# A change to a kernel

A Trainium2 kernel in Tile. Each change is traced through the code before it is run; then its result is given, and at the end why.

## The inputs

From the reference program:

~~~python
D_MODEL = 1024
BATCH = 1
SEQ = 256
DEPTH = 2
N_A_LAYERS = DEPTH // 2
N_B_LAYERS = DEPTH - N_A_LAYERS
D_FF = 2816
MACARON_WEIGHT = 0.5
D_RNN = D_MODEL
LRU_HEADS = 4
LRU_BLOCK = D_RNN // LRU_HEADS
CONV_WIDTH = 4
LRU_C = 8.0
N_HEADS = 8
HEAD_DIM = D_MODEL // N_HEADS
MOBA_BLOCK = 256
MOBA_TOPK = 3
Q_CHUNK = 16
N_BUCKETS = 32
MAX_DISTANCE = 128
RMS_EPS = 1e-6
kernel_name = "yoco_rglru_moba_macaron"
_drawn_inputs = setup_inputs
def setup_inputs(seed: int = 0) -> dict:
    key = jax.random.key(seed)
    ks = iter(jax.random.split(key, 64))
    def nrm(shape, scale):
        return jax.random.normal(next(ks), shape, jnp.float32) * scale
    def gain(shape):
        return 1.0 + nrm(shape, 0.05)
    d, f = D_MODEL, D_FF
    u = jax.random.uniform(next(ks), (N_A_LAYERS, D_RNN), jnp.float32, 0.9, 0.999)
    return {
        "x": nrm((BATCH, SEQ, d), 1.0),
        "ffn1_pre_g": gain((DEPTH, d)),
        "ffn1_post_g": gain((DEPTH, d)),
        "ffn1_w_gate": nrm((DEPTH, d, f), d ** -0.5),
        "ffn1_w_up": nrm((DEPTH, d, f), d ** -0.5),
        "ffn1_w_down": nrm((DEPTH, f, d), f ** -0.5),
        "ffn2_pre_g": gain((DEPTH, d)),
        "ffn2_post_g": gain((DEPTH, d)),
        "ffn2_w_gate": nrm((DEPTH, d, f), d ** -0.5),
        "ffn2_w_up": nrm((DEPTH, d, f), d ** -0.5),
        "ffn2_w_down": nrm((DEPTH, f, d), f ** -0.5),
        "mix_pre_g": gain((DEPTH, d)),
        "mix_post_g": gain((DEPTH, d)),
        "lru_w_in": nrm((N_A_LAYERS, d, 2 * D_RNN), d ** -0.5),
        "lru_b_in": nrm((N_A_LAYERS, 2 * D_RNN), 0.02),
        "lru_conv_w": nrm((N_A_LAYERS, CONV_WIDTH, D_RNN), CONV_WIDTH ** -0.5),
        "lru_conv_b": nrm((N_A_LAYERS, D_RNN), 0.02),
        "lru_w_r": nrm((N_A_LAYERS, LRU_HEADS, LRU_BLOCK, LRU_BLOCK), LRU_BLOCK ** -0.5),
        "lru_b_r": nrm((N_A_LAYERS, D_RNN), 0.02),
        "lru_w_i": nrm((N_A_LAYERS, LRU_HEADS, LRU_BLOCK, LRU_BLOCK), LRU_BLOCK ** -0.5),
        "lru_b_i": nrm((N_A_LAYERS, D_RNN), 0.02),
        "lru_lambda": jnp.log(u / (1.0 - u)),
        "lru_w_out": nrm((N_A_LAYERS, D_RNN, d), D_RNN ** -0.5),
        "lru_b_out": nrm((N_A_LAYERS, d), 0.02),
        "kv_norm_g": gain((d,)),
        "w_kv": nrm((d, 2 * N_HEADS * HEAD_DIM), d ** -0.5),
        "attn_w_q": nrm((N_B_LAYERS, d, N_HEADS * HEAD_DIM), d ** -0.5),
        "attn_w_o": nrm((N_B_LAYERS, N_HEADS * HEAD_DIM, d), (N_HEADS * HEAD_DIM) ** -0.5),
        "rel_bias": nrm((N_HEADS, N_BUCKETS), 0.5),
    }
def setup_inputs(seed=0):
    import zlib
    import numpy as np
    out = dict(_drawn_inputs(seed))
    spreads = {}
    factors = {'lru_b_r': 8.0, 'lru_b_i': 8.0}
    for name, (base, spread) in spreads.items():
        noise = np.random.default_rng([zlib.crc32(name.encode()), seed]).standard_normal(out[name].shape)
        drawn = base * np.exp(spread * noise) if base else spread * noise
        out[name] = __import__('jax').numpy.asarray(drawn.astype(out[name].dtype))
    for name, factor in factors.items():
        out[name] = (out[name] * factor).astype(out[name].dtype)
    return out
~~~

## The kernel

This version passes the check below.

~~~python
import math
from contextlib import ExitStack
import concourse.bass as bass
import concourse.tile as tile
from concourse import mybir
from concourse.masks import make_identity
from concourse._compat import with_exitstack
F32 = mybir.dt.float32
F32R = mybir.dt.float32r
BF16 = mybir.dt.bfloat16
AF = mybir.ActivationFunctionType
ALU = mybir.AluOpType
AX = mybir.AxisListType
P = 128
D = 1024
S = 256
NT = S // P
KD = D // P
FF = 2816
FC = 256
NFC = FF // FC
NH = 8
HD = 128
NB = 32
CW = 4
EPS = 1e-6
LRU_C = 8.0
WB = 512
NEG = -1.0e30
AHEAD = 4
WBUFS = 5
RBUFS = 3
KB1 = 12
KB2 = 8
class Prog:
    def __init__(self):
        self.steps = []
    def add(self, fn, *pieces):
        self.steps.append((fn, pieces))
    def run(self, prepare, ahead):
        order, seen = [], set()
        for _, pieces in self.steps:
            for p in pieces:
                if p not in seen:
                    seen.add(p)
                    order.append(p)
        at = {p: n for n, p in enumerate(order)}
        done = 0
        used = -1
        for fn, pieces in self.steps:
            for p in pieces:
                used = max(used, at[p])
            while done < len(order) and done <= used + ahead:
                prepare(order[done])
                done += 1
            fn()
@with_exitstack
def trunk_kernel(ctx, tc, t, out):
    nc = tc.nc
    cp = ctx.enter_context(tc.tile_pool(name="cp", bufs=1))
    wp = ctx.enter_context(tc.tile_pool(name="wp", bufs=WBUFS))
    ws = ctx.enter_context(tc.tile_pool(name="ws", bufs=2))
    ps = ctx.enter_context(tc.tile_pool(name="ps", bufs=2, space=bass.MemoryType.PSUM))
    prog = Prog()
    uid = [0]
    def nm(s):
        uid[0] += 1
        return f"{s}_{uid[0]}"
    def big(dtype=F32, shape=(P, D)):
        return ws.tile(list(shape), dtype, tag="big", name=nm("big"), bufs=11)
    def kb1(dtype=F32):
        return ws.tile([P, S], dtype, tag="kb1", name=nm("kb1"), bufs=KB1)
    def acc(tt):
        return ps.tile([P, D], F32, tag=f"acc{tt}", name=nm("acc"), bufs=1)
    def bank():
        return ps.tile([P, 512], F32, tag="bank", name=nm("bank"), bufs=2)
    def trb():
        return ps.tile([P, 512], F32, tag="trb", name=nm("trb"), bufs=2)
    def small(w=1):
        return ws.tile([P, w], F32, tag=f"small{w}", name=nm("small"), bufs=12)
    x0 = t["x"].rearrange("b s d -> (b s) d")
    x = []
    for tt in range(NT):
        xt = cp.tile([P, D], F32, tag=f"x{tt}", name=f"x{tt}")
        nc.sync.dma_start(xt, x0[tt * P:(tt + 1) * P, :])
        x.append(xt)
    ident = cp.tile([P, P], F32, tag="ident", name="ident")
    make_identity(nc, ident)
    mhalf = cp.tile([P, 1], F32, tag="mhalf", name="mhalf")
    nc.gpsimd.memset(mhalf, -0.5)
    rows = cp.tile([P, P], F32, tag="rows", name="rows")
    nc.vector.memset(rows, 0.0)
    lrow = cp.tile([P, P], F32, tag="lrow", name="lrow")
    nc.vector.memset(lrow, 0.0)
    col_of = {}
    at = 0
    for name, n in (("ffn1_pre_g", 16), ("mix_pre_g", 16), ("ffn2_pre_g", 16), ("kv_norm_g", 8),
                    ("lru_b_in", 16), ("lru_conv_w", 32), ("lru_conv_b", 8), ("lru_b_r", 8),
                    ("lru_b_i", 8)):
        a = t[name]
        if len(a.shape) == 1:
            src = a.rearrange("(k p) -> k p", p=P)
        elif len(a.shape) == 2:
            src = a.rearrange("l (k p) -> (l k) p", p=P)
        else:
            src = a.rearrange("l w (k p) -> (l w k) p", p=P)
        nc.scalar.dma_start(rows[at:at + n, :], src)
        col_of[name] = at
        at += n
    nc.scalar.dma_start(lrow[:KD, :], t["lru_lambda"].rearrange("l (k p) -> (l k) p", p=P))
    cols = cp.tile([P, 2, P], F32, tag="cols", name="cols")
    pc = trb()
    nc.tensor.transpose(pc[:, 0:P], rows, ident)
    nc.tensor.transpose(pc[:, P:2 * P], lrow, ident)
    nc.vector.tensor_copy(cols, pc[:, 0:2 * P].rearrange("p (a b) -> p a b", b=P))
    def col(name, i, n=1):
        c = col_of[name] + i
        return cols[:, 0, c:c + n]
    lam = cols[:, 1, 0:KD]
    sp = cp.tile([P, 6, KD], F32, tag="sp", name="sp")
    spp, spn = sp[:, 4, :], sp[:, 5, :]
    def lru_consts():
        e, z, z2, pl = sp[:, 0, :], sp[:, 1, :], sp[:, 2, :], sp[:, 3, :]
        nc.scalar.activation(e, lam, AF.Abs)
        nc.scalar.activation(e, e, AF.Exp, scale=-1.0)
        nc.vector.tensor_scalar(z, e, 2.0, None, op0=ALU.add)
        nc.vector.reciprocal(z, z)
        nc.vector.tensor_mul(z, e, z)
        nc.vector.tensor_mul(z2, z, z)
        nc.vector.memset(pl, 2.0 / 17.0)
        for c in (15, 13, 11, 9, 7, 5, 3, 1):
            nc.vector.tensor_mul(pl, pl, z2)
            nc.vector.tensor_scalar(pl, pl, 2.0 / c, None, op0=ALU.add)
        nc.vector.tensor_mul(pl, pl, z)
        nc.vector.tensor_scalar(z, lam, -1.0, 0.0, op0=ALU.mult, op1=ALU.max)
        nc.vector.tensor_add(pl, pl, z)
        nc.vector.tensor_scalar(spp, pl, LRU_C, None, op0=ALU.mult)
        nc.vector.tensor_scalar(spn, pl, -LRU_C, None, op0=ALU.mult)
    pieces = {}
    def prepare(key):
        kind = key[0]
        raw = wp.tile([P, 2048], F32, tag="raw", name=nm("raw"), bufs=RBUFS)
        if kind == "gu":
            _, gate, up, l, c, kh = key
            v = raw.rearrange("p (k g f) -> p k g f", k=4, g=2)
            for g, name in ((0, gate), (1, up)):
                src = t[name][l, kh * 512:(kh + 1) * 512, c * FC:(c + 1) * FC]
                nc.sync.dma_start(v[:, :, g, :], src.rearrange("(k p) f -> p k f", p=P))
        elif kind == "rows":
            _, name, l, k2 = key
            src = t[name][l, k2 * 256:(k2 + 1) * 256, :]
            nc.sync.dma_start(raw.rearrange("p (k f) -> p k f", k=2),
                              src.rearrange("(k p) f -> p k f", p=P))
        elif kind == "cols":
            _, name, l, c, kh = key
            a = t[name] if l is None else t[name][l]
            src = a[kh * 512:(kh + 1) * 512, c * WB:(c + 1) * WB]
            nc.sync.dma_start(raw.rearrange("p (k f) -> p k f", k=4),
                              src.rearrange("(k p) f -> p k f", p=P))
        else:
            _, name, l = key
            nc.sync.dma_start(raw.rearrange("p (k f) -> p k f", k=8),
                              t[name][l].rearrange("h (k p) j -> p (h k) j", p=P))
        hi = wp.tile([P, 2048], F32R, tag="whi", name=nm("whi"))
        lo = wp.tile([P, 2048], F32R, tag="wlo", name=nm("wlo"))
        nc.scalar.activation(hi, raw, AF.Copy)
        nc.vector.tensor_sub(lo, raw, hi.bitcast(F32))
        pieces[key] = (hi, lo)
    def mm3(o, a, b, start, stop):
        nc.tensor.matmul(o, a[0], b[0], start=start, stop=False)
        nc.tensor.matmul(o, a[0], b[1], start=False, stop=False)
        nc.tensor.matmul(o, a[1], b[0], start=False, stop=stop)
    def split(hi, lo, src):
        nc.scalar.activation(hi, src, AF.Copy)
        nc.vector.tensor_sub(lo, src, hi.bitcast(F32))
    def rstd_of(src, half):
        junk = ws.tile([P, D], BF16, tag="kb2", name=nm("junk"), bufs=KB2)
        ss, m, r = small(), small(), small()
        nc.scalar.activation(junk, src, AF.Square, accum_out=ss)
        f = 4.0 if half else 1.0
        nc.gpsimd.tensor_scalar(m, ss, f / D, f * EPS, op0=ALU.mult, op1=ALU.add)
        nc.gpsimd.tensor_tensor(r, m, mhalf, op=ALU.pow)
        return r
    def gain(name, l):
        g = ws.tile([P, D], F32, tag="gain", name=nm("gain"), bufs=2)
        a = t[name][l:l + 1, :]
        nc.sync.dma_start(g, a.broadcast_to([P, D]))
        return g
    def post(tt, src, g, half, split_out=None):
        r = rstd_of(src, half)
        for h in range(2):
            sl = slice(h * 512, (h + 1) * 512)
            y = ws.tile([P, 512], F32, tag="kb2", name=nm("y"), bufs=KB2)
            nc.vector.scalar_tensor_tensor(y, src[:, sl], r, g[:, sl], op0=ALU.mult, op1=ALU.mult)
            nc.vector.tensor_add(x[tt][:, sl], x[tt][:, sl], y)
            if split_out is not None:
                nc.sync.dma_start(split_out[:, sl], x[tt][:, sl])
    def pre(tt, name, i):
        hi, lo = big(F32R), big(F32R)
        for h in range(2):
            pt = trb()
            for k in range(4):
                kk = 4 * h + k
                nc.tensor.transpose(pt[:, k * P:(k + 1) * P], x[tt][:, kk * P:(kk + 1) * P], ident)
            xg = ws.tile([P, 512], F32, tag="kb2", name=nm("xg"), bufs=KB2)
            nc.vector.tensor_tensor(xg.rearrange("p (k s) -> p k s", k=4),
                                    pt.rearrange("p (k s) -> p k s", k=4),
                                    col(name, i * KD + 4 * h, 4).unsqueeze(2).to_broadcast([P, 4, P]),
                                    op=ALU.mult)
            sl = slice(h * 512, (h + 1) * 512)
            split(hi[:, sl], lo[:, sl], xg)
        r = rstd_of(x[tt], False)
        return (hi, lo), r
    def stat(a, k):
        return a[0][:, k * P:(k + 1) * P], a[1][:, k * P:(k + 1) * P]
    def ffn(which, l, pre_state, after):
        gate, up, down = (f"ffn{which}_w_{n}" for n in ("gate", "up", "down"))
        hT, psum_acc, gus, hid = {}, {}, {}, {}
        g = {}
        def load_gain():
            g[0] = gain(f"ffn{which}_post_g", l)
        prog.add(load_gain)
        def gu(c, tt):
            keys = [("gu", gate, up, l, c, kh) for kh in range(2)]
            def go():
                (xa, r) = pre_state[tt]
                b = bank()
                for kh in range(2):
                    w = pieces[keys[kh]]
                    wv = [a.rearrange("p (k f) -> p k f", k=4) for a in w]
                    for k in range(4):
                        mm3(b, stat(xa, 4 * kh + k), [a[:, k, :] for a in wv],
                            kh == 0 and k == 0, kh == 1 and k == 3)
                sl = ws.tile([P, FC], F32, tag="kb1", name=nm("sil"), bufs=KB1)
                hd = ws.tile([P, FC], F32, tag="kb1", name=nm("hid"), bufs=KB1)
                nc.scalar.activation(sl, b[:, 0:FC], AF.Silu, scale=r)
                nc.vector.scalar_tensor_tensor(hd, b[:, FC:], r, sl, op0=ALU.mult, op1=ALU.mult)
                hid[c, tt] = hd
            prog.add(go, *keys)
        def tr(c, tt):
            def go():
                pt = trb()
                hd = hid.pop((c, tt))
                for k in range(2):
                    nc.tensor.transpose(pt[:, k * P:(k + 1) * P], hd[:, k * P:(k + 1) * P], ident)
                hi = ws.tile([P, FC], F32R, tag="kb1", name=nm("hThi"), bufs=KB1)
                lo = ws.tile([P, FC], F32R, tag="kb1", name=nm("hTlo"), bufs=KB1)
                split(hi, lo, pt[:, 0:FC])
                hT[c, tt] = (hi, lo)
            prog.add(go)
        def dn(c, tt, ks=(0, 1)):
            key = ("rows", down, l, c)
            for k in ks:
                def go(k=k):
                    if c == 0 and k == 0:
                        psum_acc[tt] = acc(tt)
                    o = psum_acc[tt]
                    w = [a.rearrange("p (k f) -> p k f", k=2) for a in pieces[key]]
                    for h in range(2):
                        sl = slice(h * 512, (h + 1) * 512)
                        mm3(o[:, sl], stat(hT[c, tt], k), [a[:, k, sl] for a in w],
                            c == 0 and k == 0, c == NFC - 1 and k == 1)
                prog.add(go, key)
        L = NFC - 1
        order = [(0, 0), (1, 0), (0, 1), (1, 1)] + [(c, tt) for c in range(2, L) for tt in range(NT)]
        for n, u in enumerate(order):
            gu(*u)
            if n >= 1:
                tr(*order[n - 1])
            if n >= 2:
                dn(*order[n - 2])
        gu(L, 0)
        tr(L - 1, 1)
        dn(L - 1, 0, (0,))
        tr(L, 0)
        dn(L - 1, 0, (1,))
        dn(L, 0)
        prog.add(lambda: after(0, psum_acc[0], g[0]))
        gu(L, 1)
        dn(L - 1, 1, (0,))
        tr(L, 1)
        dn(L - 1, 1, (1,))
        dn(L, 1)
        prog.add(lambda: after(1, psum_acc[1], g[0]))
    def between(name, i, state, half=True):
        def after(tt, src, g):
            post(tt, src, g, half)
            state[tt] = pre(tt, name, i)
        return after
    def linear(name, l, c, tt, state, use):
        keys = [("cols", name, l, c, kh) for kh in range(2)]
        def go():
            xa, r = state[tt]
            b = bank()
            for kh in range(2):
                w = [a.rearrange("p (k f) -> p k f", k=4) for a in pieces[keys[kh]]]
                for k in range(4):
                    mm3(b, stat(xa, 4 * kh + k), [a[:, k, :] for a in w],
                        kh == 0 and k == 0, kh == 1 and k == 3)
            use(b, r)
        prog.add(go, *keys)
    def recurrent(l, state, after):
        st = {}
        def start():
            st["g"] = gain("mix_post_g", l)
            bo = ws.tile([P, D], F32, tag="gain", name=nm("bout"), bufs=2)
            nc.sync.dma_start(bo, t["lru_b_out"][l:l + 1, :].broadcast_to([P, D]))
            st["bo"] = bo
        prog.add(start)
        def proj(c, tt):
            def use(b, r):
                sb = ws.tile([P, WB], F32, tag="kb2", name=nm("psb"), bufs=KB2)
                nc.scalar.activation(sb, b, AF.Copy, scale=r)
                st["sb", c, tt] = sb
            linear("lru_w_in", l, c, tt, state, use)
        def turn(c):
            def go():
                st["pt", c] = []
                if c < 2:
                    xp = big(shape=(P, 4, S))
                    st["xp", c] = xp
                else:
                    st["ge", c] = big(shape=(P, 4, S))
                for b2 in range(2):
                    pt = trb().rearrange("p (c s) -> p c s", c=2)
                    for ci in range(2):
                        ct = 2 * b2 + ci
                        for tt in range(NT):
                            nc.tensor.transpose(pt[:, ci, tt * P:(tt + 1) * P],
                                                st["sb", c, tt][:, ct * P:(ct + 1) * P], ident)
                        bias = col("lru_b_in", 16 * l + 4 * c + ct)
                        if c < 2:
                            nc.scalar.activation(xp[:, ct, :], pt[:, ci, :], AF.Identity, bias=bias)
                        else:
                            nc.scalar.activation(st["ge", c][:, ct, :], pt[:, ci, :], AF.Gelu_apprx_tanh,
                                                 bias=bias)
            prog.add(go)
        def conv(c):
            def go():
                xp = st["xp", c]
                cv = big(shape=(P, 4, S))
                hi, lo = big(F32R, (P, 4, S)), big(F32R, (P, 4, S))
                for ct in range(4):
                    k = 4 * c + ct
                    wcol = [col("lru_conv_w", (l * CW + w) * KD + k) for w in range(CW)]
                    nc.scalar.activation(cv[:, ct, :], xp[:, ct, :], AF.Identity, scale=wcol[3],
                                         bias=col("lru_conv_b", l * KD + k))
                    for w in (2, 1, 0):
                        back = CW - 1 - w
                        nc.vector.scalar_tensor_tensor(cv[:, ct, back:], xp[:, ct, 0:S - back], wcol[w],
                                                       cv[:, ct, back:], op0=ALU.mult, op1=ALU.add)
                split(hi, lo, cv)
                st["cv", c], st["cvs", c] = cv, (hi, lo)
            prog.add(go)
        def gates(c):
            kr, ki = ("heads", "lru_w_r", l), ("heads", "lru_w_i", l)
            def go():
                rr, ii = big(shape=(P, 4, S)), big(shape=(P, 4, S))
                hi, lo = st["cvs", c]
                for hh in range(2):
                    h = 2 * c + hh
                    for jt in range(2):
                        b = bank().rearrange("p (g s) -> p g s", g=2)
                        for gi, key in ((0, kr), (1, ki)):
                            w = [a.rearrange("p (k f) -> p k f", k=8) for a in pieces[key]]
                            for kt in range(2):
                                mm3(b[:, gi, :], [a[:, 2 * h + kt, jt * P:(jt + 1) * P] for a in w],
                                    (hi[:, 2 * hh + kt, :], lo[:, 2 * hh + kt, :]), kt == 0, kt == 1)
                        ct = 2 * hh + jt
                        k = l * KD + 4 * c + ct
                        nc.scalar.activation(rr[:, ct, :], b[:, 0, :], AF.Sigmoid, bias=col("lru_b_r", k))
                        nc.scalar.activation(ii[:, ct, :], b[:, 1, :], AF.Sigmoid, bias=col("lru_b_i", k))
                st["r", c], st["i", c] = rr, ii
            prog.add(go, kr, ki)
        def scan(c):
            def go():
                rr, ii, cv = st["r", c], st["i", c], st["cv", c]
                th, a, u = big(shape=(P, 4, S)), big(shape=(P, 4, S)), ii
                nc.vector.tensor_mul(u, ii, cv)
                for ct in range(4):
                    k = 4 * c + ct
                    nc.scalar.activation(th[:, ct, :], rr[:, ct, :], AF.Tanh, scale=spp[:, k:k + 1])
                for ct in range(4):
                    k = 4 * c + ct
                    nc.scalar.activation(a[:, ct, :], rr[:, ct, :], AF.Exp, scale=spn[:, k:k + 1])
                a2 = rr
                nc.scalar.activation(a2, a, AF.Square)
                nc.vector.scalar_tensor_tensor(th, a2, 1.0, th, op0=ALU.add, op1=ALU.mult)
                nc.scalar.activation(th, th, AF.Sqrt)
                nc.vector.tensor_mul(u, u, th)
                h = cv
                for ct in range(4):
                    nc.vector.tensor_tensor_scan(h[:, ct, :], a[:, ct, :], u[:, ct, :], 0.0,
                                                 op0=ALU.mult, op1=ALU.add)
                st["h", c] = h
            prog.add(go)
        def gated(c):
            def go():
                h = st["h", c]
                hi, lo = big(F32R, (P, 4, S)), big(F32R, (P, 4, S))
                nc.vector.tensor_mul(h, h, st["ge", 2 + c])
                split(hi, lo, h)
                st["hs", c] = (hi, lo)
            prog.add(go)
        def o_proj(k, tt):
            key = ("rows", "lru_w_out", l, k // 2)
            def go():
                if k == 0:
                    st["acc", tt] = acc(tt)
                o = st["acc", tt]
                hi, lo = st["hs", k // 4]
                a = (hi[:, k % 4, tt * P:(tt + 1) * P], lo[:, k % 4, tt * P:(tt + 1) * P])
                w = [b.rearrange("p (k f) -> p k f", k=2) for b in pieces[key]]
                for h in range(2):
                    sl = slice(h * 512, (h + 1) * 512)
                    mm3(o[:, sl], a, [b[:, k % 2, sl] for b in w], k == 0, k == KD - 1)
            prog.add(go, key)
        def fin(tt):
            def go():
                m = big()
                nc.vector.tensor_add(m, st["acc", tt], st["bo"])
                after(tt, m, st["g"])
            prog.add(go)
        proj(0, 0)
        proj(0, 1)
        turn(0)
        proj(1, 0)
        conv(0)
        proj(1, 1)
        gates(0)
        turn(1)
        scan(0)
        proj(2, 0)
        conv(1)
        proj(2, 1)
        gates(1)
        turn(2)
        scan(1)
        proj(3, 0)
        gated(0)
        proj(3, 1)
        for k in range(2):
            for tt in range(NT):
                o_proj(k, tt)
        turn(3)
        for k in range(2, 4):
            for tt in range(NT):
                o_proj(k, tt)
        gated(1)
        for tt in range(NT):
            for k in range(4, 8):
                o_proj(k, tt)
            fin(tt)
    kvt = {}
    def shared_kv(state):
        def proj(c, tt):
            def use(b, r):
                if c < 2:
                    sb = ws.tile([P, WB], F32, tag="kb2", name=nm("psb"), bufs=KB2)
                    nc.scalar.activation(sb, b, AF.Copy, scale=r)
                    kvt["sb", c, tt] = sb
                else:
                    if (c, tt) == (2, 0):
                        kvt["v"] = [big() for _ in range(NT)]
                    sl = slice((c - 2) * WB, (c - 1) * WB)
                    nc.scalar.activation(kvt["v"][tt][:, sl], b, AF.Copy, scale=r)
            linear("w_kv", None, c, tt, state, use)
        def turn(c):
            def go():
                kt = big(shape=(P, 4, S))
                for b2 in range(2):
                    pt = trb().rearrange("p (c s) -> p c s", c=2)
                    for ci in range(2):
                        ct = 2 * b2 + ci
                        for tt in range(NT):
                            nc.tensor.transpose(pt[:, ci, tt * P:(tt + 1) * P],
                                                kvt["sb", c, tt][:, ct * P:(ct + 1) * P], ident)
                    nc.vector.tensor_copy(kt[:, 2 * b2:2 * b2 + 2, :], pt)
                kvt["k", c] = kt
            prog.add(go)
        proj(0, 0)
        proj(1, 0)
        proj(0, 1)
        proj(1, 1)
        turn(0)
        proj(2, 0)
        turn(1)
        proj(2, 1)
        proj(3, 0)
        proj(3, 1)
    tb = cp.tile([P, NH, S], F32, tag="tb", name="tb")
    def bias_tables():
        Y = 512
        oh = big(shape=(P, Y))
        nc.scalar.dma_start(oh[:NB, 0:Y], t["onehot"])
        rb = small(8)
        nc.scalar.dma_start(rb[:NB, 0:NH], t["rel_bias"].rearrange("h b -> b h"))
        b = bank()
        nc.tensor.matmul(b[:NH, :], rb[:NB, 0:NH], oh[:NB, 0:Y], start=True, stop=True)
        rr = big(shape=(P, Y))
        nc.vector.memset(rr[:NH, S:], NEG)
        nc.vector.tensor_copy(rr[:NH, 0:S], b[:NH, 0:S])
        dp = ctx.enter_context(tc.tile_pool(name="dp", bufs=1, space=bass.MemoryType.DRAM))
        scratch = dp.tile([NH, P, Y], F32, tag="skew", name="skew")
        nc.scalar.dma_start(scratch, rr[:NH, 0:Y].unsqueeze(1).to_broadcast([NH, P, Y]))
        src = bass.AP(tensor=scratch.tensor, offset=scratch.offset + 127,
                      ap=[[Y - 1, P], [P * Y, NH], [1, S]])
        nc.scalar.dma_start(tb, src)
    def attention(j, l, state, after):
        st = {}
        scale = HD ** -0.5
        def start():
            st["g"] = gain("mix_post_g", l)
        prog.add(start)
        def proj(c, tt):
            def use(b, r):
                sb = ws.tile([P, WB], F32, tag="kb2", name=nm("psb"), bufs=KB2)
                nc.scalar.activation(sb, b, AF.Copy, scale=r)
                st["sb", c, tt] = sb
            linear("attn_w_q", j, c, tt, state, use)
        def turn(c, b2):
            def go():
                pt = trb().rearrange("p (c s) -> p c s", c=2)
                for ci in range(2):
                    ct = 2 * b2 + ci
                    for tt in range(NT):
                        nc.tensor.transpose(pt[:, ci, tt * P:(tt + 1) * P],
                                            st["sb", c, tt][:, ct * P:(ct + 1) * P], ident)
                hi = ws.tile([P, 2, S], F32R, tag="kb2", name=nm("qhi"), bufs=KB2)
                lo = ws.tile([P, 2, S], F32R, tag="kb2", name=nm("qlo"), bufs=KB2)
                split(hi, lo, pt)
                st["q", 4 * c + 2 * b2] = (hi[:, 0, :], lo[:, 0, :])
                st["q", 4 * c + 2 * b2 + 1] = (hi[:, 1, :], lo[:, 1, :])
            prog.add(go)
        def scores(h, ti):
            def go():
                w = (ti + 1) * P
                b = bank()
                q = [a[:, ti * P:(ti + 1) * P] for a in st["q", h]]
                if ti == 0:
                    st["k", h] = kb1(F32R), kb1(F32R)
                    split(*st["k", h], kvt["k", h // 4][:, h % 4, :])
                kk = [a[:, 0:w] for a in st["k", h]]
                mm3(b[:, 0:w], q, kk, True, True)
                s = ws.tile([P, S], F32, tag="kb1", name=nm("s"), bufs=KB1)
                nc.vector.scalar_tensor_tensor(s[:, 0:w], b[:, 0:w], scale, tb[:, h, S - w:],
                                               op0=ALU.mult, op1=ALU.add)
                mx, sm, ri = small(), small(), small()
                nc.vector.tensor_reduce(mx, s[:, 0:w], axis=AX.X, op=ALU.max, negate=True)
                nc.scalar.activation(s[:, 0:w], s[:, 0:w], AF.Exp, bias=mx, accum_out=sm)
                nc.vector.reciprocal(ri, sm)
                nc.vector.tensor_scalar(s[:, 0:w], s[:, 0:w], ri, None, op0=ALU.mult)
                st["p", h, ti] = s
            prog.add(go)
        def mix(h):
            def go():
                pt = trb()
                p0, p1 = st["p", h, 0], st["p", h, 1]
                nc.tensor.transpose(pt[:, 0:P], p0[:, 0:P], ident)
                nc.tensor.transpose(pt[:, P:2 * P], p1[:, 0:P], ident)
                nc.tensor.transpose(pt[:, 2 * P:3 * P], p1[:, P:2 * P], ident)
                hi = ws.tile([P, 3 * P], F32R, tag="kb2", name=nm("pThi"), bufs=KB2)
                lo = ws.tile([P, 3 * P], F32R, tag="kb2", name=nm("pTlo"), bufs=KB2)
                split(hi, lo, pt[:, 0:3 * P])
                b = bank()
                vs = kb1(F32R), kb1(F32R)
                for jt in range(2):
                    sl = slice(jt * HD, (jt + 1) * HD)
                    split(vs[0][:, sl], vs[1][:, sl], kvt["v"][jt][:, h * HD:(h + 1) * HD])
                v = [[a[:, jt * HD:(jt + 1) * HD] for a in vs] for jt in range(2)]
                mm3(b[:, 0:S], v[0], (hi[:, 0:S], lo[:, 0:S]), True, False)
                mm3(b[:, P:S], v[1], (hi[:, S:], lo[:, S:]), False, True)
                oh = ws.tile([P, S], F32R, tag="kb1", name=nm("ohi"), bufs=KB1)
                ol = ws.tile([P, S], F32R, tag="kb1", name=nm("olo"), bufs=KB1)
                split(oh, ol, b[:, 0:S])
                st["o", h] = (oh, ol)
            prog.add(go)
        def o_proj(h, tt):
            key = ("rows", "attn_w_o", j, h // 2)
            def go():
                if h == 0:
                    st["acc", tt] = acc(tt)
                o = st["acc", tt]
                a = [b[:, tt * P:(tt + 1) * P] for b in st["o", h]]
                w = [b.rearrange("p (k f) -> p k f", k=2) for b in pieces[key]]
                for hf in range(2):
                    sl = slice(hf * 512, (hf + 1) * 512)
                    mm3(o[:, sl], a, [b[:, h % 2, sl] for b in w], h == 0, h == NH - 1)
            prog.add(go, key)
        proj(0, 0)
        proj(0, 1)
        turn(0, 0)
        turn(0, 1)
        proj(1, 0)
        for h in (0, 1):
            scores(h, 0)
            scores(h, 1)
        proj(1, 1)
        mix(0)
        mix(1)
        turn(1, 0)
        turn(1, 1)
        for h in range(2, 8):
            scores(h, 0)
            scores(h, 1)
            for tt in range(NT):
                o_proj(h - 2, tt)
            mix(h)
        for tt in range(NT):
            o_proj(6, tt)
            o_proj(7, tt)
            prog.add(lambda tt=tt: after(tt, st["acc", tt], st["g"]))
    s1 = {}
    def begin():
        for tt in range(NT):
            s1[tt] = pre(tt, "ffn1_pre_g", 0)
        lru_consts()
        bias_tables()
    prog.add(begin)
    s2, s3, s4, s5, s6, s7 = ({} for _ in range(6))
    ffn(1, 0, s1, between("mix_pre_g", 0, s2))
    recurrent(0, s2, between("ffn2_pre_g", 0, s3, half=False))
    ffn(2, 0, s3, between("kv_norm_g", 0, s4))
    shared_kv(s4)
    prog.add(lambda: s5.update({tt: pre(tt, "ffn1_pre_g", 1) for tt in range(NT)}))
    ffn(1, 1, s5, between("mix_pre_g", 1, s6))
    attention(0, 1, s6, between("ffn2_pre_g", 1, s7, half=False))
    def last(tt, src, g):
        post(tt, src, g, True, out.rearrange("b s d -> (b s) d")[tt * P:(tt + 1) * P, :])
    ffn(2, 1, s7, last)
    prog.run(prepare, AHEAD)
_INS = ["x", "ffn1_pre_g", "ffn1_post_g", "ffn1_w_gate", "ffn1_w_up", "ffn1_w_down",
        "ffn2_pre_g", "ffn2_post_g", "ffn2_w_gate", "ffn2_w_up", "ffn2_w_down",
        "mix_pre_g", "mix_post_g", "lru_w_in", "lru_b_in", "lru_conv_w", "lru_conv_b",
        "lru_w_r", "lru_b_r", "lru_w_i", "lru_b_i", "lru_lambda", "lru_w_out", "lru_b_out",
        "kv_norm_g", "w_kv", "attn_w_q", "attn_w_o", "rel_bias"]
_OUTS = [((1, S, D), "float32")]
def _onehot():
    import numpy as np
    n = np.maximum(255 - np.arange(512), 0)
    exact = NB // 2
    nf = np.maximum(n, 1).astype(np.float32)
    large = exact + (np.log(nf / np.float32(exact)) / np.float32(math.log(128 / exact))
                     * np.float32(NB - exact)).astype(np.int32)
    bucket = np.where(n < exact, n, np.minimum(large, NB - 1))
    return (np.arange(NB)[:, None] == bucket[None, :]).astype(np.float32)
def kernel(**inputs):
    import numpy as _np
    import concourse.bacc as _bacc
    import concourse.tile as _tile
    from concourse import mybir as _mybir
    from concourse.bass_utils import run_bass_kernel_spmd as _run
    nc = _bacc.Bacc("TRN2", target_bir_lowering=False, num_devices=1)
    arrays, args = {}, {}
    given = {name: inputs[name] for name in _INS}
    given["onehot"] = _onehot()
    for name, a in given.items():
        a = _np.ascontiguousarray(a)
        arrays[f"in_{name}_dram"] = a
        args[name] = nc.dram_tensor(f"in_{name}_dram", a.shape, _mybir.dt.from_np(a.dtype),
                                    kind="ExternalInput").ap()
    outs = []
    for i, (shape, dtype) in enumerate(_OUTS):
        dt = _mybir.dt.from_np(_np.dtype(dtype))
        outs.append(nc.dram_tensor(f"out_{i}_dram", shape, dt, kind="ExternalOutput").ap())
    with _tile.TileContext(nc) as tc:
        trunk_kernel(tc, args, *outs)
    r = _run(nc, [arrays], core_ids=[0])
    got = tuple(r.results[0][f"out_{i}_dram"] for i in range(len(_OUTS)))
    return got[0]
~~~

## The check

Each version is built for the chip and then run in the instruction-level simulator with its race detector on. The run must end, and the outputs must be finite and agree with the reference within bounds. A version can fail by a data race, a semaphore race, a deadlock, NaN or inf, wrong values, a read of memory that it has not written, or a refusal by the build. The simulator fills memory that was never written with NaN and refuses most reads of bytes that still belong to an earlier tile. Tile gives a tile its slot at its first write; tiles of one tag take their slots in the order in which the code first writes them, while other ready work may be reordered; a deadlock over slots is found when the kernel is built. The race detector takes semaphore waits and drains, with what follows from them, as order. Queue order serves between TensorE's matmuls and transposes, except in the row-tile case below; on another engine it does not order a compute instruction's write after an earlier compute instruction's read, whatever the distance. It also counts as data races, when nothing orders them, two engines on one PSUM bank and 32-partition quadrant, reads included; two matmuls from different row tiles of one tiling mode into one bank and quadrant; and two Pool instructions in which different Q7 cores both read or both write the same 16 partitions, the cores being counted from each operand's start partition. A wait on an engine's compute instruction covers its earlier compute instructions. Most reads of SBUF or PSUM bytes last written under another tensor's name are refused, padding included.

## Change 1, to the kernel above

~~~diff
--- before.py
+++ after.py
@@ -29,9 +29,11 @@
 NEG = -1.0e30
 AHEAD = 4
 WBUFS = 5
-RBUFS = 3
+RBUFS = 5
+SPLIT = 512
+BIGS = 14
 KB1 = 12
-KB2 = 8
+KB2 = 6
 class Prog:
     def __init__(self):
         self.steps = []
@@ -67,7 +69,7 @@
         uid[0] += 1
         return f"{s}_{uid[0]}"
     def big(dtype=F32, shape=(P, D)):
-        return ws.tile(list(shape), dtype, tag="big", name=nm("big"), bufs=11)
+        return ws.tile(list(shape), dtype, tag="big", name=nm("big"), bufs=BIGS)
     def kb1(dtype=F32):
         return ws.tile([P, S], dtype, tag="kb1", name=nm("kb1"), bufs=KB1)
     def acc(tt):
@@ -88,38 +90,34 @@
     make_identity(nc, ident)
     mhalf = cp.tile([P, 1], F32, tag="mhalf", name="mhalf")
     nc.gpsimd.memset(mhalf, -0.5)
-    rows = cp.tile([P, P], F32, tag="rows", name="rows")
-    nc.vector.memset(rows, 0.0)
-    lrow = cp.tile([P, P], F32, tag="lrow", name="lrow")
-    nc.vector.memset(lrow, 0.0)
     col_of = {}
-    at = 0
-    for name, n in (("ffn1_pre_g", 16), ("mix_pre_g", 16), ("ffn2_pre_g", 16), ("kv_norm_g", 8),
-                    ("lru_b_in", 16), ("lru_conv_w", 32), ("lru_conv_b", 8), ("lru_b_r", 8),
-                    ("lru_b_i", 8)):
-        a = t[name]
-        if len(a.shape) == 1:
-            src = a.rearrange("(k p) -> k p", p=P)
-        elif len(a.shape) == 2:
-            src = a.rearrange("l (k p) -> (l k) p", p=P)
-        else:
-            src = a.rearrange("l w (k p) -> (l w k) p", p=P)
-        nc.scalar.dma_start(rows[at:at + n, :], src)
-        col_of[name] = at
-        at += n
-    nc.scalar.dma_start(lrow[:KD, :], t["lru_lambda"].rearrange("l (k p) -> (l k) p", p=P))
-    cols = cp.tile([P, 2, P], F32, tag="cols", name="cols")
-    pc = trb()
-    nc.tensor.transpose(pc[:, 0:P], rows, ident)
-    nc.tensor.transpose(pc[:, P:2 * P], lrow, ident)
-    nc.vector.tensor_copy(cols, pc[:, 0:2 * P].rearrange("p (a b) -> p a b", b=P))
+    cols = {}
+    def load_rows(tag, names):
+        rows = cp.tile([P, P], F32, tag="rows", name=nm("rows"))
+        nc.vector.memset(rows, 0.0)
+        at = 0
+        for name, n in names:
+            a = t[name]
+            if len(a.shape) == 1:
+                src = a.rearrange("(k p) -> k p", p=P)
+            elif len(a.shape) == 2:
+                src = a.rearrange("l (k p) -> (l k) p", p=P)
+            else:
+                src = a.rearrange("l w (k p) -> (l w k) p", p=P)
+            nc.scalar.dma_start(rows[at:at + n, :], src)
+            col_of[name] = (tag, at)
+            at += n
+        cols[tag] = cp.tile([P, P], F32, tag=f"cols{tag}", name=nm("cols"))
+        pc = trb()
+        nc.tensor.transpose(pc[:, 0:P], rows, ident)
+        nc.vector.tensor_copy(cols[tag], pc[:, 0:P])
     def col(name, i, n=1):
-        c = col_of[name] + i
-        return cols[:, 0, c:c + n]
-    lam = cols[:, 1, 0:KD]
+        tag, c = col_of[name]
+        return cols[tag][:, c + i:c + i + n]
     sp = cp.tile([P, 6, KD], F32, tag="sp", name="sp")
     spp, spn = sp[:, 4, :], sp[:, 5, :]
     def lru_consts():
+        lam = col("lru_lambda", 0, KD)
         e, z, z2, pl = sp[:, 0, :], sp[:, 1, :], sp[:, 2, :], sp[:, 3, :]
         nc.scalar.activation(e, lam, AF.Abs)
         nc.scalar.activation(e, e, AF.Exp, scale=-1.0)
@@ -134,37 +132,43 @@
         nc.vector.tensor_mul(pl, pl, z)
         nc.vector.tensor_scalar(z, lam, -1.0, 0.0, op0=ALU.mult, op1=ALU.max)
         nc.vector.tensor_add(pl, pl, z)
-        nc.vector.tensor_scalar(spp, pl, LRU_C, None, op0=ALU.mult)
+        nc.vector.tensor_scalar(spp, pl, LRU_C / 2, None, op0=ALU.mult)
         nc.vector.tensor_scalar(spn, pl, -LRU_C, None, op0=ALU.mult)
     pieces = {}
     def prepare(key):
         kind = key[0]
-        raw = wp.tile([P, 2048], F32, tag="raw", name=nm("raw"), bufs=RBUFS)
-        if kind == "gu":
-            _, gate, up, l, c, kh = key
-            v = raw.rearrange("p (k g f) -> p k g f", k=4, g=2)
-            for g, name in ((0, gate), (1, up)):
-                src = t[name][l, kh * 512:(kh + 1) * 512, c * FC:(c + 1) * FC]
-                nc.sync.dma_start(v[:, :, g, :], src.rearrange("(k p) f -> p k f", p=P))
-        elif kind == "rows":
-            _, name, l, k2 = key
-            src = t[name][l, k2 * 256:(k2 + 1) * 256, :]
-            nc.sync.dma_start(raw.rearrange("p (k f) -> p k f", k=2),
-                              src.rearrange("(k p) f -> p k f", p=P))
-        elif kind == "cols":
-            _, name, l, c, kh = key
-            a = t[name] if l is None else t[name][l]
-            src = a[kh * 512:(kh + 1) * 512, c * WB:(c + 1) * WB]
-            nc.sync.dma_start(raw.rearrange("p (k f) -> p k f", k=4),
-                              src.rearrange("(k p) f -> p k f", p=P))
-        else:
-            _, name, l = key
-            nc.sync.dma_start(raw.rearrange("p (k f) -> p k f", k=8),
-                              t[name][l].rearrange("h (k p) j -> p (h k) j", p=P))
         hi = wp.tile([P, 2048], F32R, tag="whi", name=nm("whi"))
         lo = wp.tile([P, 2048], F32R, tag="wlo", name=nm("wlo"))
-        nc.scalar.activation(hi, raw, AF.Copy)
-        nc.vector.tensor_sub(lo, raw, hi.bitcast(F32))
+        for half in range(2):
+            raw = wp.tile([P, 1024], F32, tag="raw", name=nm("raw"), bufs=RBUFS)
+            if kind == "gu":
+                _, gate, up, l, c, kh = key
+                src = t[up if half else gate][l, kh * 512:(kh + 1) * 512, c * FC:(c + 1) * FC]
+                src = src.rearrange("(k p) f -> p k f", p=P)
+                sub, n = [a.rearrange("p (k g f) -> p k g f", k=4, g=2)[:, :, half, :] for a in (hi, lo)], 4
+            else:
+                sub = [a[:, half * 1024:(half + 1) * 1024] for a in (hi, lo)]
+                if kind == "rows":
+                    _, name, l, k2 = key
+                    k = 2 * k2 + half
+                    src, n = t[name][l, k * P:(k + 1) * P, :].rearrange("p (k f) -> p k f", k=4), 4
+                elif kind == "cols":
+                    _, name, l, c, kh = key
+                    a = t[name] if l is None else t[name][l]
+                    k = 4 * kh + 2 * half
+                    src = a[k * P:(k + 2) * P, c * WB:(c + 1) * WB].rearrange("(k p) f -> p k f", p=P)
+                    n = 2
+                else:
+                    _, name, l = key
+                    src = t[name][l, 2 * half:2 * half + 2].rearrange("h (k p) j -> p (h k) j", p=P)
+                    n = 4
+                sub = [a.rearrange("p (k f) -> p k f", k=n) for a in sub]
+            rv = raw.rearrange("p (k f) -> p k f", k=n)
+            nc.sync.dma_start(rv, src)
+            for q in range(0, n, n // 2):
+                sl = slice(q, q + n // 2)
+                nc.scalar.activation(sub[0][:, sl, :], rv[:, sl, :], AF.Copy)
+                nc.vector.tensor_sub(sub[1][:, sl, :], rv[:, sl, :], sub[0][:, sl, :].bitcast(F32))
         pieces[key] = (hi, lo)
     def mm3(o, a, b, start, stop):
         nc.tensor.matmul(o, a[0], b[0], start=start, stop=False)
@@ -213,7 +217,7 @@
         return (hi, lo), r
     def stat(a, k):
         return a[0][:, k * P:(k + 1) * P], a[1][:, k * P:(k + 1) * P]
-    def ffn(which, l, pre_state, after):
+    def ffn(which, l, pre_state, after, middle=None):
         gate, up, down = (f"ffn{which}_w_{n}" for n in ("gate", "up", "down"))
         hT, psum_acc, gus, hid = {}, {}, {}, {}
         g = {}
@@ -264,6 +268,8 @@
         L = NFC - 1
         order = [(0, 0), (1, 0), (0, 1), (1, 1)] + [(c, tt) for c in range(2, L) for tt in range(NT)]
         for n, u in enumerate(order):
+            if n == 6 and middle is not None:
+                prog.add(middle)
             gu(*u)
             if n >= 1:
                 tr(*order[n - 1])
@@ -375,22 +381,23 @@
         def scan(c):
             def go():
                 rr, ii, cv = st["r", c], st["i", c], st["cv", c]
-                th, a, u = big(shape=(P, 4, S)), big(shape=(P, 4, S)), ii
+                s, q, u = big(shape=(P, 4, S)), big(shape=(P, 4, S)), ii
                 nc.vector.tensor_mul(u, ii, cv)
                 for ct in range(4):
                     k = 4 * c + ct
-                    nc.scalar.activation(th[:, ct, :], rr[:, ct, :], AF.Tanh, scale=spp[:, k:k + 1])
+                    nc.scalar.activation(s[:, ct, :], rr[:, ct, :], AF.Sigmoid, scale=spn[:, k:k + 1])
                 for ct in range(4):
                     k = 4 * c + ct
-                    nc.scalar.activation(a[:, ct, :], rr[:, ct, :], AF.Exp, scale=spn[:, k:k + 1])
-                a2 = rr
-                nc.scalar.activation(a2, a, AF.Square)
-                nc.vector.scalar_tensor_tensor(th, a2, 1.0, th, op0=ALU.add, op1=ALU.mult)
-                nc.scalar.activation(th, th, AF.Sqrt)
-                nc.vector.tensor_mul(u, u, th)
+                    nc.scalar.activation(rr[:, ct, :], rr[:, ct, :], AF.Tanh, scale=spp[:, k:k + 1])
+                nc.vector.tensor_scalar(q, s, -1.0, 1.0, op0=ALU.mult, op1=ALU.add)
+                nc.vector.reciprocal(q, q)
+                nc.vector.tensor_mul(u, u, q)
+                nc.vector.tensor_mul(s, s, q)
+                nc.scalar.activation(rr, rr, AF.Sqrt)
+                nc.vector.tensor_mul(u, u, rr)
                 h = cv
                 for ct in range(4):
-                    nc.vector.tensor_tensor_scan(h[:, ct, :], a[:, ct, :], u[:, ct, :], 0.0,
+                    nc.vector.tensor_tensor_scan(h[:, ct, :], s[:, ct, :], u[:, ct, :], 0.0,
                                                  op0=ALU.mult, op1=ALU.add)
                 st["h", c] = h
             prog.add(go)
@@ -422,28 +429,25 @@
                 after(tt, m, st["g"])
             prog.add(go)
         proj(0, 0)
+        proj(1, 0)
         proj(0, 1)
         turn(0)
-        proj(1, 0)
         conv(0)
         proj(1, 1)
+        turn(1)
         gates(0)
-        turn(1)
+        conv(1)
+        proj(2, 0)
         scan(0)
-        proj(2, 0)
-        conv(1)
+        gates(1)
         proj(2, 1)
-        gates(1)
+        scan(1)
         turn(2)
-        scan(1)
         proj(3, 0)
+        proj(3, 1)
         gated(0)
-        proj(3, 1)
-        for k in range(2):
-            for tt in range(NT):
-                o_proj(k, tt)
         turn(3)
-        for k in range(2, 4):
+        for k in range(4):
             for tt in range(NT):
                 o_proj(k, tt)
         gated(1)
@@ -478,17 +482,8 @@
                     nc.vector.tensor_copy(kt[:, 2 * b2:2 * b2 + 2, :], pt)
                 kvt["k", c] = kt
             prog.add(go)
-        proj(0, 0)
-        proj(1, 0)
-        proj(0, 1)
-        proj(1, 1)
-        turn(0)
-        proj(2, 0)
-        turn(1)
-        proj(2, 1)
-        proj(3, 0)
-        proj(3, 1)
-    tb = cp.tile([P, NH, S], F32, tag="tb", name="tb")
+        return proj, turn
+    tb = []
     def bias_tables():
         Y = 512
         oh = big(shape=(P, Y))
@@ -503,10 +498,12 @@
         dp = ctx.enter_context(tc.tile_pool(name="dp", bufs=1, space=bass.MemoryType.DRAM))
         scratch = dp.tile([NH, P, Y], F32, tag="skew", name="skew")
         nc.scalar.dma_start(scratch, rr[:NH, 0:Y].unsqueeze(1).to_broadcast([NH, P, Y]))
-        src = bass.AP(tensor=scratch.tensor, offset=scratch.offset + 127,
-                      ap=[[Y - 1, P], [P * Y, NH], [1, S]])
-        nc.scalar.dma_start(tb, src)
-    def attention(j, l, state, after):
+        for q in range(2):
+            src = bass.AP(tensor=scratch.tensor, offset=scratch.offset + 127 + 4 * q * P * Y,
+                          ap=[[Y - 1, P], [P * Y, 4], [1, S]])
+            tb.append(big(shape=(P, 4, S)))
+            nc.scalar.dma_start(tb[q], src)
+    def attention(j, l, state, kv_state, after):
         st = {}
         scale = HD ** -0.5
         def start():
@@ -520,14 +517,15 @@
             linear("attn_w_q", j, c, tt, state, use)
         def turn(c, b2):
             def go():
+                if b2 == 0:
+                    st["qs", c] = big(F32R, (P, 4, S)), big(F32R, (P, 4, S))
                 pt = trb().rearrange("p (c s) -> p c s", c=2)
                 for ci in range(2):
                     ct = 2 * b2 + ci
                     for tt in range(NT):
                         nc.tensor.transpose(pt[:, ci, tt * P:(tt + 1) * P],
                                             st["sb", c, tt][:, ct * P:(ct + 1) * P], ident)
-                hi = ws.tile([P, 2, S], F32R, tag="kb2", name=nm("qhi"), bufs=KB2)
-                lo = ws.tile([P, 2, S], F32R, tag="kb2", name=nm("qlo"), bufs=KB2)
+                hi, lo = [a[:, 2 * b2:2 * b2 + 2, :] for a in st["qs", c]]
                 split(hi, lo, pt)
                 st["q", 4 * c + 2 * b2] = (hi[:, 0, :], lo[:, 0, :])
                 st["q", 4 * c + 2 * b2 + 1] = (hi[:, 1, :], lo[:, 1, :])
@@ -543,7 +541,7 @@
                 kk = [a[:, 0:w] for a in st["k", h]]
                 mm3(b[:, 0:w], q, kk, True, True)
                 s = ws.tile([P, S], F32, tag="kb1", name=nm("s"), bufs=KB1)
-                nc.vector.scalar_tensor_tensor(s[:, 0:w], b[:, 0:w], scale, tb[:, h, S - w:],
+                nc.vector.scalar_tensor_tensor(s[:, 0:w], b[:, 0:w], scale, tb[h // 4][:, h % 4, S - w:],
                                                op0=ALU.mult, op1=ALU.add)
                 mx, sm, ri = small(), small(), small()
                 nc.vector.tensor_reduce(mx, s[:, 0:w], axis=AX.X, op=ALU.max, negate=True)
@@ -587,44 +585,67 @@
                     sl = slice(hf * 512, (hf + 1) * 512)
                     mm3(o[:, sl], a, [b[:, h % 2, sl] for b in w], h == 0, h == NH - 1)
             prog.add(go, key)
-        proj(0, 0)
-        proj(0, 1)
-        turn(0, 0)
-        turn(0, 1)
-        proj(1, 0)
-        for h in (0, 1):
+        kv_proj, kv_turn = shared_kv(kv_state)
+        for c in range(2):
+            kv_proj(c, 0)
+            kv_proj(c, 1)
+            kv_turn(c)
+        kv_proj(2, 0)
+        kv_proj(2, 1)
+        for c in range(2):
+            proj(c, 0)
+            proj(c, 1)
+            turn(c, 0)
+            turn(c, 1)
+            if c == 0:
+                for h in range(3):
+                    scores(h, 0)
+                    scores(h, 1)
+        kv_proj(3, 0)
+        mix(0)
+        scores(3, 0)
+        scores(3, 1)
+        mix(1)
+        scores(4, 0)
+        scores(4, 1)
+        kv_proj(3, 1)
+        mix(2)
+        for h in range(5, 8):
             scores(h, 0)
             scores(h, 1)
-        proj(1, 1)
-        mix(0)
-        mix(1)
-        turn(1, 0)
-        turn(1, 1)
-        for h in range(2, 8):
-            scores(h, 0)
-            scores(h, 1)
-            for tt in range(NT):
-                o_proj(h - 2, tt)
-            mix(h)
-        for tt in range(NT):
-            o_proj(6, tt)
-            o_proj(7, tt)
-            prog.add(lambda tt=tt: after(tt, st["acc", tt], st["g"]))
-    s1 = {}
+            o_proj(h - 5, 0)
+            o_proj(h - 5, 1)
+            mix(h - 2)
+        for h in range(3, 6):
+            o_proj(h, 0)
+            if h < 5:
+                mix(h + 3)
+        for h in range(6, 8):
+            o_proj(h, 0)
+        prog.add(lambda: after(0, st["acc", 0], st["g"]))
+        for h in range(3, 8):
+            o_proj(h, 1)
+        prog.add(lambda: after(1, st["acc", 1], st["g"]))
+    s1, s2, s3, s4, s5, s6, s7 = ({} for _ in range(7))
     def begin():
+        load_rows("first", (("ffn1_pre_g", 16),))
         for tt in range(NT):
             s1[tt] = pre(tt, "ffn1_pre_g", 0)
+    begin()
+    def later():
+        load_rows("rest", (("mix_pre_g", 16), ("ffn2_pre_g", 16), ("kv_norm_g", 8), ("lru_b_in", 16),
+                           ("lru_conv_w", 32), ("lru_conv_b", 8), ("lru_b_r", 8), ("lru_b_i", 8),
+                           ("lru_lambda", 8)))
         lru_consts()
-        bias_tables()
-    prog.add(begin)
-    s2, s3, s4, s5, s6, s7 = ({} for _ in range(6))
-    ffn(1, 0, s1, between("mix_pre_g", 0, s2))
+    def both(tt, src, g):
+        post(tt, src, g, True)
+        s5[tt] = pre(tt, "ffn1_pre_g", 1)
+        s4[tt] = pre(tt, "kv_norm_g", 0)
+    ffn(1, 0, s1, between("mix_pre_g", 0, s2), later)
     recurrent(0, s2, between("ffn2_pre_g", 0, s3, half=False))
-    ffn(2, 0, s3, between("kv_norm_g", 0, s4))
-    shared_kv(s4)
-    prog.add(lambda: s5.update({tt: pre(tt, "ffn1_pre_g", 1) for tt in range(NT)}))
-    ffn(1, 1, s5, between("mix_pre_g", 1, s6))
-    attention(0, 1, s6, between("ffn2_pre_g", 1, s7, half=False))
+    ffn(2, 0, s3, both)
+    ffn(1, 1, s5, between("mix_pre_g", 1, s6), bias_tables)
+    attention(0, 1, s6, s4, between("ffn2_pre_g", 1, s7, half=False))
     def last(tt, src, g):
         post(tt, src, g, True, out.rearrange("b s d -> (b s) d")[tt * P:(tt + 1) * P, :])
     ffn(2, 1, s7, last)
~~~

### Trace

1. Hunks in order.
- Constants: `RBUFS` 3→5, `KB2` 8→6, new `BIGS = 14`; `SPLIT` is unused.
- `big`: 11→14 slots.
- Column loading: `load_rows` with tag `rows` (bufs 1), tiles `colsfirst` and `colsrest`; `lrow` goes.
- `lru_consts`: `spp` halved.
- `prepare`: `raw` becomes [P,1024], two per piece, four copies and four subtractions.
- `ffn`: a `middle` step at n==6.
- `scan`: new algebra with Sigmoid and Tanh.
- `recurrent`: new order.
- `shared_kv`: returns its closures.
- `tb`: two `big` tiles.
- `attention`: takes `kv_state`, queries live in `big`, new order.
- Tail: `begin()` called directly, plus `later` and `both`.

2. SBUF space per partition.
- cp: 8192 (x) + 512 (ident) + 4 + 512 (rows) + 1024 (two cols) + 192 (sp) = 10436.
- wp: 10·8192 + 5·4096 = 102400.
- ws: 14·4096 + 12·1024 + 6·2048 + 2·4096 + 12·4 + 12·32 = 90544.
- Total: 203380 bytes. The Trainium skill's SBUF page gives about 208 KiB usable, so it fits with about 9 KiB spare. PSUM stays at 2+2+2+2 = 8 banks.

3. Are the columns right and written before they are read? "first" holds 16 rows. "rest" holds 16+16+8+16+32+8+8+8+8 = 120 rows, under 128. `later` runs at n==6 of the first ffn. The first read of `mix_pre_g` is in `after` at that ffn's end, and `lam` is read inside `lru_consts`, after `load_rows("rest", ...)`. The second `rows` tile waits only for the first transpose. `nc.vector.memset(rows, 0.0)` covers the remaining rows. Closed.

4. `prepare`.
- For "gu", n=4: raw [P,4,256] goes to `[:, :, half, :]` of a (k g f) view, the old layout.
- For "rows", half h is row block 2·k2+h, 1024 columns as 4×256, landing at h·1024; old position k·1024.
- For "cols", k = 4kh+2·half gives two row blocks of 512 at half·1024.
- For "heads", heads 2·half and 2·half+1 give four 256-wide blocks.
- The q loop covers 0 and n/2, hence all columns. The bytes match the old layout.

5. `scan` algebra. With z = 8·softplus·r: s = sigmoid(−z). q = 1/(1−s) = 1+e^(−z). s·q = e^(−z), the decay. Tanh(z/2) = (1−a)/(1+a), and its root times (1+a) is sqrt(1−a²). `LRU_C / 2` supplies z/2. The values agree with the old ones.

6. `recurrent`, `big` slots in code order, starting from s2 = 4.
- turn(0) brings 5. conv(0) reaches 8, then 7. turn(1) brings 8. gates(0) reaches 10, then 8.
- conv(1) reaches 11, then 10. scan(0) reaches 12, then 8. gates(1) reaches 10, then 8. scan(1) reaches 10, then 6.
- turn(2) brings 7, and later phases stay below 14.
- `kb2`: at most three or four `psb` tiles live of 6.
- Weight pieces: C0 is 0,1; C1 is 2,3; heads 4,5; C2 6,7; C3 8,9. Piece 9 needs slot 4, freed by gates(1), which precedes proj(3,0). Piece 5 needs slot 0, freed by proj(0,1). No cycle.

7. `both` and ffn(1,1), `big` slots. `both` creates s5 (hi, lo for two tt, 4) and s4 (4). bias_tables adds `oh`, `rr`, `tb[0]`, `tb[1]`: 8+4 = 12, then 10 once the scratch copy is done. At the end of ffn(1,1), s6[0] makes 12, s5[0] goes, s6[1] makes 12 again, s5[1] goes. Entering attention: s4 4 + s6 4 + tb 2 = 10.

8. Attention in code order.
- kv_proj(0,*) and kv_turn(0): `kt = big(...)`, 11.
- kv_proj(1,*) and kv_turn(1): 12.
- kv_proj(2,0): `kvt["v"] = [big() for _ in range(NT)]`, v[0] written, 13. kv_proj(2,1) writes v[1], 14.
- proj(0,0), proj(0,1): `psb` in `kb2` only.
- turn(0,0): `st["qs", c] = big(F32R, (P, 4, S)), big(F32R, (P, 4, S))`, written by `split(hi, lo, pt)`: 16 wanted, 14 exist.

9. Does anything release before that write? The last readers are:
- s4[0]: kv_proj(3,0), and s4[1]: kv_proj(3,1).
- s6[0]: proj(1,0), and s6[1]: proj(1,1).
- tb[0] and kt0: scores of h=3. tb[1] and kt1: scores of h=7.
- v[0], v[1]: the mixes up to h=7.

All are coded after turn(0,0), so all 14 slots are held. The `kb2`-resident query halves of the old code, and its separate `cp` tile `tb`, did not load this tag.

10. Could the scheduler hoist a releaser, since other ready work may be reordered? proj(1,0) comes after `for h in range(3): scores(h, 0); scores(h, 1)`. It and those six score steps each call `bank()`, a tag with two slots whose tiles are first written in code order. The first score bank is written by `mm3(b[:, 0:w], q, kk, True, True)`, whose `q` is the unwritten `qs` tile. So the bank of proj(1,0) cannot be taken before scores(2,1)'s, and proj(1,1), kv_proj(3,0) and kv_proj(3,1) stand behind the same queue. The `tb` reads of scores(3..7) need query data too, and the last reads of `kt` and `v` are splits that first write `kb1` tiles, coded after the `s` tile of scores(0,0), so the order of that tag holds them.

11. The cycle: `qs` hi waits for a `big` slot; a slot waits for proj(1,*), kv_proj(3,*), a score or a mix; each waits, by the order of a tag or by data, for scores(0,0); scores(0,0) waits for `qs`. Even if `hi` found a place, `lo` would need another.

12. Remaining places. The `kb1` tag: each head holds two k tiles and two s tiles; three heads coded ahead of mix(0) hold 6 s tiles plus transient k pairs, within 12, so far. `tb` offsets: +127+4·q·P·Y selects heads 4q..4q+3, matching `tb[h // 4][:, h % 4, ...]`. The later `kb1` counts were not completed, as the cycle precedes them.

13. Weighing: columns, piece layouts, algebra, space and the recurrent order all hold. The `big` tag needs 16 slots at the first query split against 14, and reordering is shut off by the `bank` order. This is certain on every schedule and would be met when slots are assigned at build. The forecast is a deadlock over slots.

Verdict before the run: it deadlocks (chance of passing: 4 in 100).

### Result

The version deadlocked.

~~~text
DeadlockException: Deadlock detected!
Tile big_1169_6348 (needed by I-6355, InstActivation from kernel.py::178) is waiting for a slot of tag 'big' of pool 'ws' (bufs=14); all of that tag's slots are held by big_1082_5865, big_1083_5866, big_1104_5965, big_1105_5966, big_1127_6076, big_1142_6171, big_1154_6237, big_1155_6238, big_767_4219, big_768_4220, big_799_4346, big_800_4347, big_881_4759, big_882_4761.
Tile whi_1213_6468 (needed by I-6472, InstActivation from kernel.py::170) is waiting for a slot of tag 'whi' of pool 'wp' (bufs=5); all of that tag's slots are held by whi_1145_6184, whi_1149_6198, whi_1157_6266, whi_1161_6280, whi_1209_6454.
Tile raw_1232_6574 (needed by I-6575, InstDMACopy from kernel.py::167) is waiting for a slot of tag 'raw' of pool 'wp' (bufs=5); all of that tag's slots are held by raw_1215_6470, raw_1216_6476, raw_1227_6554, raw_1228_6560, raw_1231_6568.
If the tiles on a line above must be live at the same time, raise bufs= for their tag or give some of them another tag.
  line 687, in kernel: with _tile.TileContext(nc) as tc:
~~~

## Trying a fix

Steps 8 to 11 found it. big_1169_6348 is the first `qs` tile, written at kernel.py::178; the 14 holders are s4, s6, `tb`, `kt` and `v`. Coding `kv_proj(3, *)` before the queries frees s4's four slots. The whi and raw lines follow from it.

~~~diff
--- before.py
+++ after.py
@@ -593,4 +593,6 @@
         kv_proj(2, 0)
         kv_proj(2, 1)
+        kv_proj(3, 0)
+        kv_proj(3, 1)
         for c in range(2):
             proj(c, 0)
@@ -602,5 +604,4 @@
                     scores(h, 0)
                     scores(h, 1)
-        kv_proj(3, 0)
         mix(0)
         scores(3, 0)
@@ -609,11 +610,10 @@
         scores(4, 0)
         scores(4, 1)
-        kv_proj(3, 1)
         mix(2)
         for h in range(5, 8):
+            o_proj(h - 5, 0)
+            o_proj(h - 5, 1)
             scores(h, 0)
             scores(h, 1)
-            o_proj(h - 5, 0)
-            o_proj(h - 5, 1)
             mix(h - 2)
         for h in range(3, 6):
~~~

After `kv_proj(3, 1)` ten `big` slots remain held; the first `qs` pair makes 12, and the second at most 14. No space is added. In code order `kb1` would have wanted 13 at scores(5, 0); with `o_proj` ahead it peaks at 11 of 12. Weight pieces keep their order of release. The main risk is a race or a value error that the failed build hid. Chance of passing: 86 in 100.

The patched version passed the check.

The run confirms that the two edits together suffice; it does not test either alone, and the version was not run on a chip. The patch cures the slot cycle and gives up coding `kv_proj(3, 0)` just before `mix(0)` and `kv_proj(3, 1)` just before `mix(2)`. "Weight pieces keep their order of release" is false: the last two `w_kv` pieces now precede every `attn_w_q` piece. Whether the `o_proj` edit was needed stays open.

## Why change 1 failed

A tile gets its slot at its first write, so a first write that finds no free slot can go ahead only if the last use of some holder can run before it. Tiles of one tag are first written in code order, so `bank` kept the freeing projections behind the blocked scores. Both rules come from the check's text. Before the change, queries lived in `kb2`, `tb` in `cp`, and the shared keys and values were finished before attention began.

On a chip. The build stops while the instructions are being ordered, so no program exists and nothing reaches a chip.

The trace in hindsight. The forecast was right, and steps 8 to 11 decided it. The space sum recounts to 10436 + 102400 + 90544 = 203380, and the 120 rows and the scan algebra also recount. Step 7 is wrong in two counts, without effect. In `bias_tables` the last read of `oh` is coded before the first write of `rr`, and the last read of `rr` before the first write of `tb[0]`, so the tag reaches 10 there in code order, not 12. At the end of that ffn, `gu(L, 0)` is the last reader of `s5[0]` and is coded before the `after` that writes `s6[0]`, and `gu(L, 1)` stands in the same way to `s5[1]` and `s6[1]`, so the peak is again 10, not 12. Its total of 10 entering attention is right. The trace did not foresee the `whi` and `raw` lines, which follow from the same block. Step 12 left the later `kb1` counts open: with `o_proj` coded before the scores, as in the patched version, they reach 11 of 12 and it passed. In the failing order they reach 13 at `scores(5, 0)`, unless the scheduler runs `o_proj(0, …)` first; no run settles that.

To carry over. When a change moves long-lived tiles into a shared tag and reorders the steps, count the live tiles of that tag in code order at each first write. Where the count exceeds the slots, check whether the last use of every holder is coded later and stands behind the waiting work, by data or by the order of another tag, such as a two-slot PSUM tag.
